# A change to a kernel

A Trainium2 kernel in Tile. Each change is traced through the code before it is run; then its result is given, and at the end why.

## The inputs

From the reference program:

~~~python
D_MODEL = 1024
BATCH = 1
SEQ = 1024
DEPTH = 1
CTX_LEN = 256
GRID_W = 64
HEAD_DIM = 128
N_HEADS_GDN = 4
N_HEADS_RET = 4
W_GDN = N_HEADS_GDN * HEAD_DIM
W_RET = N_HEADS_RET * HEAD_DIM
MIX_WIDTH = W_GDN + W_RET
IN_COLS = 4 * W_GDN + 4 * N_HEADS_GDN + 4 * W_RET
CONV_K = 5
CHUNK = 64
D_FF = ((8 * D_MODEL + 3 * 256 - 1) // (3 * 256)) * 256
ROPE_THETA = 10000.0
ROPE_SEQ_PAIRS = 16
ROPE_ROW_PAIRS = 24
ROPE_COL_PAIRS = 24
HALF = HEAD_DIM // 2
NORM_EPS = 1e-6
kernel_name = "hybrid_gdn_retention_dit_block"
_drawn_inputs = setup_inputs
def setup_inputs(seed: int = 0) -> dict:
    key = jax.random.key(seed)
    ks = jax.random.split(key, 19)
    f32 = jnp.float32
    def nrm(k, shape, scale):
        return scale * jax.random.normal(k, shape, f32)
    x = nrm(ks[0], (BATCH, SEQ, D_MODEL), 1.0)
    c = nrm(ks[1], (BATCH, D_MODEL), 1.0)
    ctx = nrm(ks[2], (BATCH, CTX_LEN, D_MODEL), 1.0)
    c_ctx = nrm(ks[3], (D_MODEL,), 1.0)
    ada_w = nrm(ks[4], (DEPTH, D_MODEL, 6 * D_MODEL), D_MODEL ** -0.5)
    ada_b = nrm(ks[5], (DEPTH, 6 * D_MODEL), 0.02)
    norm_mix_g = 1.0 + nrm(ks[6], (DEPTH, D_MODEL), 0.05)
    norm_ffn_g = 1.0 + nrm(ks[7], (DEPTH, D_MODEL), 0.05)
    w_in = nrm(ks[8], (DEPTH, D_MODEL, IN_COLS), D_MODEL ** -0.5)
    conv_w = nrm(ks[9], (DEPTH, CONV_K, 3 * W_GDN), CONV_K ** -0.5)
    gdn_a_log = jnp.log(jax.random.uniform(ks[10], (DEPTH, 2, N_HEADS_GDN), f32, 1.0, 16.0))
    dt = jnp.exp(jax.random.uniform(ks[11], (DEPTH, 2, N_HEADS_GDN), f32, math.log(1e-3), math.log(1e-1)))
    gdn_dt_bias = dt + jnp.log(-jnp.expm1(-dt))
    gdn_norm_g = 1.0 + nrm(ks[12], (DEPTH, HEAD_DIM), 0.05)
    heads = jnp.arange(N_HEADS_RET, dtype=f32)
    ret_decay_logit = jnp.log(2.0 ** (5.0 + heads) - 1.0) + nrm(ks[13], (DEPTH, 2, N_HEADS_RET), 0.01)
    ret_norm_g = 1.0 + nrm(ks[14], (DEPTH, HEAD_DIM), 0.05)
    w_out = nrm(ks[15], (DEPTH, MIX_WIDTH, D_MODEL), MIX_WIDTH ** -0.5)
    w_ffn_in = nrm(ks[16], (DEPTH, D_MODEL, 2 * D_FF), D_MODEL ** -0.5)
    w_ffn_out = nrm(ks[17], (DEPTH, D_FF, D_MODEL), D_FF ** -0.5)
    final_g = 1.0 + nrm(ks[18], (D_MODEL,), 0.05)
    return {"x": x, "c": c, "ctx": ctx, "c_ctx": c_ctx, "ada_w": ada_w, "ada_b": ada_b,
            "norm_mix_g": norm_mix_g, "norm_ffn_g": norm_ffn_g, "w_in": w_in, "conv_w": conv_w,
            "gdn_a_log": gdn_a_log, "gdn_dt_bias": gdn_dt_bias, "gdn_norm_g": gdn_norm_g,
            "ret_decay_logit": ret_decay_logit, "ret_norm_g": ret_norm_g, "w_out": w_out,
            "w_ffn_in": w_ffn_in, "w_ffn_out": w_ffn_out, "final_g": final_g}
def setup_inputs(seed=0):
    import zlib
    import numpy as np
    out = dict(_drawn_inputs(seed))
    spreads = {}
    factors = {'gdn_norm_g': 3.69, 'ret_norm_g': 3.294}
    for name, (base, spread) in spreads.items():
        noise = np.random.default_rng([zlib.crc32(name.encode()), seed]).standard_normal(out[name].shape)
        drawn = base * np.exp(spread * noise) if base else spread * noise
        out[name] = jnp.asarray(drawn.astype(out[name].dtype))
    for name, factor in factors.items():
        out[name] = (out[name] * factor).astype(out[name].dtype)
    return out
~~~

## The kernel

This version passes the check below. Parts that the changes do not touch are left out, as marked.

~~~python
from contextlib import ExitStack, nullcontext
from itertools import zip_longest
import numpy as np
import concourse.bass as bass
import concourse.tile as tile
from concourse import mybir
F32 = mybir.dt.float32
F32R = mybir.dt.float32r
I32 = mybir.dt.int32
AF = mybir.ActivationFunctionType
ALU = mybir.AluOpType
AX = mybir.AxisListType
PSUM = bass.MemoryType.PSUM
DRAM = bass.MemoryType.DRAM
P = 128
D = 1024
KT = D // P
NCTX = 256
NLAT = 1024
NTOK = NCTX + NLAT
TT = NTOK // P
LT = NLAT // P
H = 4
DFF = 2816
FT = DFF // P
EPS = 1e-6
NEG = -200.0
GROUPS = ["rv", "rk", "rq", "rg", "z"]
class Stop(Exception):
    pass
def build(nc, tc, ap, dbg=None, stop=None, marks=None):
    root = ExitStack()
    V, S, G, T, SY = nc.vector, nc.scalar, nc.gpsimd, nc.tensor, nc.sync
    def pool(name, bufs=1, side=None, space=None):
# ... lines 35 to 42 left out
        p = es.enter_context(tc.tile_pool(name=name, bufs=bufs, **kw))
# ... lines 44 to 47 left out
    def close(p):
        p_close.pop(id(p)).close()
    def dump(name, t):
        if dbg is not None and name in dbg:
            SY.dma_start(ap["dbg_" + name], t)
    def checkpoint(name):
        if dbg is not None:
            marks.append((name, int(nc.cur_bb.bb.instructions[-1].name.split("-")[-1])))
        if stop == name:
            raise Stop()
    def bc(a, shape, axis):
        return a.unsqueeze(axis).to_broadcast(shape)
    C = pool("consts")
    dr = pool("scratch", space=DRAM)
    PS = {}
    def banks(**tags):
        if PS:
            close(PS["pool"])
        PS.update(pool=pool("psum", space=PSUM), tags=tags)
    def bank(tag, name):
        return PS["pool"].tile([P, 512], F32, tag=tag, name=name, bufs=PS["tags"][tag])
    def bank_a(name):
        return bank("pa", name)
    def bank_b(name):
        return bank("pb", name)
    def bank_c(name):
        return bank("pc", name)
    EIGHT = ["pa", "pa", "pb", "pb", "pa", "pb", "pc", "pc"]
    def const(name, shape):
        t = C.tile(shape, F32, tag=name, name=name)
        S.dma_start(t, ap[name])
        return t
    def rsqrt(pl, x, n, tag):
        y = pl.tile([P, n], F32, tag=tag + "y", name=tag + "y")
        t = pl.tile([P, n], I32, tag=tag + "t", name=tag + "t")
        u = pl.tile([P, n], F32, tag=tag + "u", name=tag + "u")
        V.tensor_scalar(t, x.bitcast(I32), 1, None, ALU.logical_shift_right)
        V.tensor_scalar(y.bitcast(I32), t, -1, 0x5F3759DF, ALU.mult, ALU.add)
        for _ in range(3):
            V.tensor_tensor(u, y, y, ALU.mult)
            V.scalar_tensor_tensor(u, u, -0.5, x, ALU.mult, ALU.mult)
            V.scalar_tensor_tensor(y, u, 1.5, y, ALU.add, ALU.mult)
        return y
    def rsqrt_mean(pl, q, n, tag, num, x=None):
        s = pl.tile([P, n], F32, tag=tag + "s", name=tag + "s")
        y = pl.tile([P, n], F32, tag=tag + "y", name=tag + "y")
        u = pl.tile([P, n], F32, tag=tag + "u", name=tag + "u")
        if x is None:
            S.activation(s, q, AF.Sqrt, bias=epsb, scale=1.0 / num)
            x = pl.tile([P, n], F32, tag=tag + "x", name=tag + "x")
            V.tensor_scalar(x, q, -0.5 / num, -0.5 * EPS, ALU.mult, ALU.add)
# ... lines 99 to 110 left out
    def softplus(pl, x, n, tag):
        a = pl.tile([P, n], F32, tag=tag + "a", name=tag + "a")
        s = pl.tile([P, n], F32, tag=tag + "s", name=tag + "s")
        q = pl.tile([P, n], F32, tag=tag + "q", name=tag + "q")
        V.scalar_tensor_tensor(a, x, -1.0, x, ALU.mult, ALU.max)
        S.activation(a, a, AF.Exp, scale=-1.0)
# ... lines 117 to 128 left out
    try:
        cc = const("cc", [P, KT, 2])
        ident = const("ident", [P, P])
        ones = const("ones", [P, P])
# ... lines 133 to 135 left out
        epsb = C.tile([P, 1], F32, tag="epsb", name="epsb")
        V.memset(epsb, EPS)
        LH = pool("lh")
        hhi = LH.tile([P, KT, NTOK], F32R, tag="hhi", name="hhi")
        hlo = LH.tile([P, KT, NTOK], F32R, tag="hlo", name="hlo")
        W = pool("w", bufs=2)
        R1 = pool("r1", bufs=2)
        P0 = pool("p0", side="right")
        csl = C.tile([P, KT, 2], F32, tag="csl", name="csl")
# ... lines 145 to 147 left out
        def load_x(t, q=S):
            xx = P0.tile([P, D], F32, tag="xt", name="xt", bufs=6)
            q.dma_start(xx, ap["ctx"][t * P:(t + 1) * P, :] if t < 2 else ap["x"][(t - 2) * P:(t - 1) * P, :])
            xts[t] = xx
        XGROUPS = [[2,3],[4,5],[6,7,8,9],[0,1]]
        cs2 = C.tile([P, KT, 2, 2], F32R, tag="cs2", name="cs2")
        S.activation(cs2[:, :, 0, :], csl, AF.Copy)
        V.tensor_tensor(cs2[:, :, 1, :], csl, cs2[:, :, 0, :].bitcast(F32), ALU.subtract)
        for k in range(KT):
            for i in range(2):
                w = P0.tile([P, 1024], F32, tag="adaw", name="adaw", bufs=5)
                last_ada = SY.dma_start(w, ap["ada_w"][k * P:(k + 1) * P, i * 1024:(i + 1) * 1024]).ins
                whi = P0.tile([P, 1024], F32R, tag="adahi", name="adahi", bufs=3)
                wlo = P0.tile([P, 1024], F32R, tag="adalo", name="adalo", bufs=3)
# ... lines 162 to 174 left out
        for i in range(2):
            rows = P0.tile([4, 1024], F32, tag="adaw", name="rows", bufs=5)
# ... lines 177 to 181 left out
        ada = C.tile([P, 16, 2], F32, tag="adaT", name="adaT")
# ... lines 183 to 185 left out
        amix = C.tile([P, 2, KT], F32, tag="amix", name="amix")
        bmix = C.tile([P, 2, KT], F32, tag="bmix", name="bmix")
# ... lines 188 to 190 left out
        def modulate(src, k, j, sl):
            n = sl.stop - sl.start
            a, b = amix[:, j, k:k + 1], bmix[:, j, k:k + 1]
            S.activation(hhi[:, k, sl], src, AF.Identity, bias=b, scale=a)
            hf = P0.tile([P, 512], F32, tag="hf", name="hf", bufs=2)
            V.tensor_scalar(hf[:, :n], src, a, b, ALU.mult, ALU.add)
            (V if k%2 else G).tensor_tensor(hlo[:, k, sl], hf[:, :n], hhi[:, k, sl].bitcast(F32), ALU.subtract)
        for gi, grp in enumerate(XGROUPS):
# ... lines 199 to 203 left out
            ms = P0.tile([P, n], F32, tag="ms%d" % gi, name="ms")
            for i, t in enumerate(grp):
                junk = P0.tile([P, D], F32, tag="junk", name="junk", bufs=1)
# ... lines 207 to 212 left out
            if gi < 2:
                xnT = P0.tile([P, KT, 256], F32, tag="xnT%d" % gi, name="xnT%d" % gi)
# ... lines 215 to 229 left out
        R2 = pool("r2", bufs=2)
        W2 = pool("w2", bufs=2)
        RD = {"rk": 0, "rv": 1, "rq": 2, "rg": 3}
        rd = dr.tile([TT, P, 4, 512], F32, tag="rd", name="rd")
        zd = dr.tile([LT, P, 512], F32, tag="zd", name="zd")
        def split(raw, hi, lo, e):
            S.activation(hi, raw, AF.Copy)
            e.tensor_tensor(lo, raw, hi.bitcast(F32), ALU.subtract)
        ada2 = C.tile([P, 2, KT], F32, tag="ada2", name="ada2")
        grow = [dr.tile([1, D], F32, tag="grow%d" % i, name="grow%d" % i) for i in range(2)]
        def ada_rest(c, half):
            c0 = c * D + half * 512
            acc = R2.tile([P, 512], F32, tag="acc", name="acc", bufs=1)
            for k in range(KT):
                if k % 2 == 0:
                    w = R2.tile([P, 2, 512], F32, tag="adaw2", name="adaw2", bufs=2)
                    SY.dma_start(w, ap["ada_w"][k * P:(k + 2) * P, c0:c0 + 512].rearrange("(a p) n -> p a n", p=P))
                if k == 0:
                    V.tensor_scalar(acc, w[:, 0], csl[:, k, 0:1], None, ALU.mult)
                else:
                    V.scalar_tensor_tensor(acc, w[:, k % 2], csl[:, k, 0:1], acc, ALU.mult, ALU.add)
            ps = bank_b("gr")
            if c in (2, 5):
                row = R2.tile([1, 512], F32, tag="row", name="row", bufs=1)
                SY.dma_start(row, ap["adarow"][c0:c0 + 512].unsqueeze(0))
                T.matmul(ps[:1, :], ones[:, 0:1], acc, start=True, stop=True)
                V.tensor_tensor(row, row, ps[:1, :], ALU.add)
                SY.dma_start(grow[0 if c == 2 else 1][:, half * 512:(half + 1) * 512], row)
            else:
                for k in range(4):
                    T.matmul(ps[:, 2 * k:2 * k + 2], acc[:, k * P:(k + 1) * P], ones[:, 0:2], start=True, stop=True)
                ks = slice(half * 4, half * 4 + 4)
                o = ada2[:, c - 3, ks]
                V.tensor_tensor(o, ps[:, 0:8].rearrange("p (k t) -> p k t", t=2)[:, :, 0],
                                adab[:, 8 * c + 4 * half:8 * c + 4 * half + 4], ALU.add)
                if c == 4:
                    V.scalar_tensor_tensor(o, o, 1.0, gffn[:, ks], ALU.add, ALU.mult)
        def weights(src, shape, e, pl, q=S, after=None):
            raw = pl.tile([P] + shape, F32, tag="wraw", name="wraw")
            if after is None:
                q.dma_start(raw, src)
            else:
                with tc.issue_after(after):
                    q.dma_start(raw, src)
            hi = pl.tile([P] + shape, F32R, tag="whi", name="whi")
            lo = pl.tile([P] + shape, F32R, tag="wlo", name="wlo")
            split(raw, hi, lo, e)
            return hi, lo
        def token_major(g, tiles, finish, store, pl, q=S, after=None):
            w = [weights(ap["wt"][g, :, 4 * kh:4 * kh + 4, :], [4, 256], V, pl, q, after) for kh in range(2)]
            c0 = (g % 2) * 256
            for t in tiles:
# ... lines 282 to 288 left out
                res = R1.tile([P, 256], F32, tag="res", name="res")
# ... lines 290 to 293 left out
        def fin_rope(t, o, res):
            cos, sin = rope[:, t, 0:64], rope[:, t, 64:128]
            ra = R1.tile([P, 2, 2, 64], F32, tag="ra", name="ra")
            o4 = o.rearrange("p (h a d) -> p h a d", a=2, d=64)
            r4 = res.rearrange("p (h a d) -> p h a d", a=2, d=64)
            V.tensor_tensor(ra.rearrange("p h a d -> p (h a) d"), o.rearrange("p (g d) -> p g d", d=64),
                            bc(cos, [P, 4, 64], 1), ALU.mult)
            for a in range(2):
                V.tensor_tensor(r4[:, :, a, :], o4[:, :, 1 - a, :], bc(sin, [P, 2, 64], 1), ALU.mult)
            for a, op in ((0, ALU.subtract), (1, ALU.add)):
                G.tensor_tensor(r4[:, :, a, :], ra[:, :, a, :], r4[:, :, a, :], op)
        def fin_copy(t, o, res):
            S.activation(res, o, AF.Copy)
        def fin_gate(t, o, res):
            S.activation(res, o, AF.Silu)
        LAT, ALL = list(range(2, TT)), list(range(2, TT)) + [0, 1]
# ... lines 310 to 313 left out
        GS = pool("gs", side="right")
        sm = {n: GS.tile([P, TT * 8], F32, tag=n, name=n)
              for n in ("g", "G", "nG", "Gt", "neG", "gl", "beta", "ab", "kds")}
        nk = GS.tile([P, TT, H], F32, tag="nk", name="nk")
        nq = GS.tile([P, LT, H], F32, tag="nq", name="nq")
        cw = GS.tile([P, 12, 5], F32, tag="cw", name="cw")
        SY.dma_start(cw, ap["cw"])
        grow_d = dr.tile([TT * 8, P], F32, tag="grow_d", name="grow_d")
        sd = dr.tile([TT, P, 10, 512], F32, tag="sd", name="sd")
        kd = sd[:, :, 4, :].rearrange("t p (h j) -> t p h j", j=P)
        vd = sd[:, :, 5, :].rearrange("t p (h j) -> t p h j", j=P)
        qd = dr.tile([LT, P, H, P], F32, tag="qd", name="qd")
        def c8(t, d):
            return slice(t * 8 + d * 4, t * 8 + d * 4 + 4)
        AB = pool("ab", side="right")
        small = {}
        for n in ("alog", "dtb"):
            small[n] = AB.tile([P, 8], F32, tag=n, name=n)
            SY.dma_start(small[n], ap[n].partition_broadcast(P))
        tri = AB.tile([P, 2, P], F32, tag="tri", name="tri")
        SY.dma_start(tri, ap["tri"])
        CHUNKS = [(0, 256), (256, 512), (768, 512)]
        wabr = AB.tile([P, KT, 16], F32, tag="wabr", name="wabr")
        SY.dma_start(wabr, ap["wab"])
        wab = AB.tile([P, KT, 32], F32R, tag="wab", name="wab")
        split(wabr, wab[:, :, 0:16], wab[:, :, 16:32], V)
        abc = AB.tile([32, NTOK], F32, tag="abc", name="abc")
# ... lines 341 to 346 left out
        ps = bank_b("abT")
        for t in range(TT):
            T.transpose(ps[:, t * 32:(t + 1) * 32], abc[:, t * P:(t + 1) * P], ident[:32, :32])
        abT = AB.tile([P, TT, 32], F32, tag="abT", name="abT")
        V.tensor_copy(abT.rearrange("p t c -> p (t c)"), ps[:, :TT * 32])
        xa = AB.tile([P, TT, 16], F32, tag="xa", name="xa")
        V.tensor_tensor(xa, abT[:, :, 0:16], abT[:, :, 16:32], ALU.add)
        av = AB.tile([P, TT * 8], F32, tag="av", name="av")
        V.tensor_tensor(av.rearrange("p (t c) -> p t c", c=8), xa[:, :, 0:8],
                        bc(small["dtb"], [P, TT, 8], 1), ALU.add)
        nA = AB.tile([P, 8], F32, tag="nA", name="nA")
        S.activation(nA, small["alog"], AF.Exp)
        V.tensor_scalar(nA, nA, -1.0, None, ALU.mult)
        sp = softplus(AB, av, TT * 8, "sp")
# ... lines 361 to 366 left out
        ps = bank_b("G")
# ... lines 368 to 372 left out
            V.tensor_copy(sm["G"].rearrange("p (t d h) -> p t d h", d=2, h=4)[:, :, d, :],
                          ps[:, d * 40:(d + 1) * 40].rearrange("p (t h) -> p t h", h=4))
        V.tensor_copy(sm["Gt"], ps[:, 80:160])
        V.tensor_scalar(sm["nG"], sm["G"], -1.0, None, ALU.mult)
# ... lines 377 to 381 left out
        ps = bank_b("GT")
        T.transpose(ps[:80, :P], sm["G"], ident)
        gT = AB.tile([80, P], F32, tag="gT", name="gT")
# ... lines 385 to 387 left out
        CV = pool("cv", side="right")
        def conv_block(b, y, lat):
            whi, wlo = weights(ap["wg"][b], [KT, P], G if b % 2 else V, W)
            u = CV.tile([P, NTOK], F32, tag="u", name="u", bufs=2)
            for c0, n in (CHUNKS[1:] if lat else CHUNKS):
                ps = bank_c("b2")
                o = ps[:, :n]
                for k in range(KT):
                    hh, hl = hhi[:, k, c0:c0 + n], hlo[:, k, c0:c0 + n]
                    T.matmul(o, whi[:, k, :], hh, start=(k == 0), stop=False)
                    T.matmul(o, whi[:, k, :], hl, start=False, stop=False)
                    T.matmul(o, wlo[:, k, :], hh, start=False, stop=(k == KT - 1))
                S.activation(u[:, c0:c0 + n], o, AF.Copy)
                S.activation(y[:, c0:c0 + n], o, AF.Copy, scale=cw[:, b, 2:3])
            segs = [(NCTX, NLAT)] if lat else [(0, NCTX), (NCTX, NLAT)]
            for i, e in ((0, V), (1, V), (3, V), (4, V)):
                for s0, n in segs:
                    sh = i - 2
                    lo, hi = s0 + max(0, -sh), s0 + n - max(0, sh)
                    e.scalar_tensor_tensor(y[:, lo:hi], u[:, lo + sh:hi + sh], cw[:, b, i:i + 1], y[:, lo:hi],
                                           ALU.mult, ALU.add)
            a0 = NCTX if lat else 0
            S.activation(y[:, a0:], y[:, a0:], AF.Silu)
        def newy():
            return CV.tile([P, NTOK], F32, tag="y", name="y", bufs=3)
        a4, b4, kds4 = (sm[n].rearrange("p (t d h) -> p t d h", d=2, h=4) for n in ("ab", "beta", "kds"))
        def kstat(h, y):
            cut = ((0, 4), (4, 4), (8, 2))
            ps = [bank_b("kt") for _ in cut]
            kts = [R2.tile([P, 2, 4, P], F32, tag="kt", name="kt", bufs=3) for _ in cut]
            for (t0, n), pt, kt in zip(cut, ps, kts):
                for t in range(n):
                    T.transpose(pt[:, t * P:(t + 1) * P], y[:, (t0 + t) * P:(t0 + t + 1) * P], ident)
                for t in range(n):
                    S.activation(kt[:, 0, t], pt[:, t * P:(t + 1) * P], AF.Square, accum_out=nk[:, t0 + t, h:h + 1])
            V.tensor_scalar(nk[:, :, h], nk[:, :, h], EPS, None, ALU.add)
            rk2 = R2.tile([P, TT], F32, tag="rk2", name="rk2", bufs=2)
            V.reciprocal(rk2, nk[:, :, h])
            V.tensor_tensor(a4[:, :, :, h], b4[:, :, :, h], bc(rk2, [P, TT, 2], 2), ALU.mult)
            V.tensor_tensor(kds4[:, :, :, h], kds4[:, :, :, h], a4[:, :, :, h], ALU.mult)
            for (t0, n), pt, kt in zip(cut, ps, kts):
                dst = [sd[t0:t0 + n, :, 6 - 3 * d, h * P:(h + 1) * P].rearrange("t p j -> p t j") for d in range(2)]
                V.tensor_tensor(kt[:, 0, :n], pt[:, :n * P].rearrange("p (t j) -> p t j", j=P),
                                bc(kds4[:, t0:t0 + n, 0, h], [P, n, P], 2), ALU.mult)
                SY.dma_start(dst[0], kt[:, 0, :n])
                for t in range(n):
                    S.activation(kt[:, 1, t], pt[:, t * P:(t + 1) * P], AF.Copy, scale=kds4[:, t0 + t, 1, h:h + 1])
                S.dma_start(dst[1], kt[:, 1, :n])
        for h in range(H):
            y = newy()
# ... lines 438 to 441 left out
        def load(pl, src, tag, bufs, shape=(P, H, P)):
            x = pl.tile(list(shape), F32, tag=tag, name=tag, bufs=bufs)
            SY.dma_start(x, src)
            return x
# ... lines 446 to 450 left out
        for h in range(H):
            y = newy()
            conv_block(h, y, True)
            if h < 2:
                ada_rest(5, h)
            S.dma_start(qd[:, :, h, :].rearrange("t p j -> p t j"),
                        y[:, NCTX:].rearrange("p (t j) -> p t j", j=P))
        checkpoint("q")
        for g in (6, 7):
            token_major(g, LAT, fin_gate, S, W2, SY)
        checkpoint("rg")
        close(W2)
        close(R2)
        GP = pool("gp")
        GU = pool("gu")
        GI = pool("gi")
        BATCH = [[0,1,2,9],[3,8,4,7],[5,6]]
        where = {t: (b, c) for b, ch in enumerate(BATCH) for c, t in enumerate(ch)}
        un = [dr.tile([P, 2, len(ch) * H, P], F32, tag="un%d" % b, name="un%d" % b) for b, ch in enumerate(BATCH)]
        def pre(t):
            b, c = where[t]
            kc = load(GP, kd[t], "kc", 2)
            pk = bank_b("kk")
            for h in range(H):
                T.matmul(pk[:, h * P:(h + 1) * P], kc[:, h, :], kc[:, h, :], start=True, stop=True)
            if t >= 2:
                qc = load(GP, qd[t - 2], "qc", 2)
                pn = bank_b("qt")
                for h in range(H):
                    T.transpose(pn[:, h * P:(h + 1) * P], qc[:, h, :], ident)
                for h in range(H):
                    S.activation(pn[:, h * P:(h + 1) * P], pn[:, h * P:(h + 1) * P], AF.Square, accum_out=nq[:, t - 2, h:h + 1])
                pq = bank_b("kq")
                for h in range(H):
                    T.matmul(pq[:, h * P:(h + 1) * P], kc[:, h, :], qc[:, h, :], start=True, stop=True)
            for d in range(2):
                gw = GP.tile([P, H, P], F32, tag="gw", name="gw", bufs=2)
                SY.dma_start(gw.rearrange("p h i -> p (h i)"),
                             grow_d[c8(t, d), :].rearrange("a b -> (a b)").partition_broadcast(P))
                e = GP.tile([P, H, P], F32, tag="e", name="e", bufs=2)
                for h in range(H):
                    col = t * 8 + d * 4 + h
                    G.tensor_scalar(e[:, h, :], gw[:, h, :], sm["nG"][:, col:col + 1], 1.0, ALU.add, ALU.mult)
                sg = 1 if d == 0 else -1
                G.affine_select(out=e, in_=e, compare_op=ALU.is_ge, fill=NEG, base=0,
                                pattern=[[0, H], [sg, P]], channel_multiplier=-sg)
                S.activation(e, e, AF.Exp)
                if t >= 2:
                    sp = GP.tile([P, 2, H, P], F32, tag="sp", name="sp", bufs=2)
                ut = GU.tile([P, H, P], F32, tag="ut", name="ut", bufs=2)
                for h in range(H):
                    col = t * 8 + d * 4 + h
                    hs = slice(h * P, (h + 1) * P)
                    abc_ = sm["ab"][:, col:col + 1]
                    V.scalar_tensor_tensor(ut[:, h, :], pk[:, hs], abc_, e[:, h, :], ALU.mult, ALU.mult)
                    if t >= 2:
                        V.scalar_tensor_tensor(sp[:, 0, h, :], pq[:, hs], abc_, e[:, h, :], ALU.mult, ALU.mult)
                SY.dma_start(un[b][:, 1 - d, c * H:(c + 1) * H, :], ut)
                if t >= 2:
                    S.activation(gw, gw, AF.Exp)
                    G.tensor_tensor(sp[:, 1], gw, qc, ALU.mult)
                    SY.dma_start(sd[t, :, 8 - 8 * d:10 - 8 * d], sp.rearrange("p a h i -> p a (h i)"))
        q32 = [slice(32 * k, 32 * k + 32) for k in range(4)]
        xds = {}
        def invert(b):
# ... lines 516 to 518 left out
            xd = xds[b] = dr.tile([4 * nb, 1024], F32, tag="xd%d" % b, name="xd%d" % b)
            yr = GI.tile([P, 1024], F32, tag="yr", name="yr", bufs=1)
# ... lines 521 to 523 left out
            L = GI.tile([P, 1024], F32, tag="L", name="L", bufs=3)
            X = GI.tile([P, 1024], F32, tag="X", name="X", bufs=2)
# ... lines 526 to 530 left out
            for j in range(31):
                n = 31 - j
                tmp = GI.tile([P, 256], F32, tag="tmp%d" % b, name="tmp", bufs=2)
                t3 = tmp[:2 * nb, :n * (j + 1)].rearrange("p (i c) -> p i c", c=j + 1)
                sh = [2 * nb, n, j + 1]
                V.tensor_tensor(t3, bc(m(L)[:, j + 1:, j], sh, 2), bc(m(X)[:, j, :j + 1], sh, 1), ALU.mult)
                xs = m(X)[:, j + 1:, :j + 1]
                V.tensor_tensor(xs, xs, t3, ALU.subtract)
            XT = GI.tile([P, 1024], F32, tag="L", name="XT", bufs=3)
# ... lines 540 to 542 left out
        def blocks(b):
            nu = len(BATCH[b]) * H
            nb = 4 * nu
            def blk(dram, k):
                return dram.rearrange("(u b) (i j) -> b i u j", b=4, j=32)[k]
            uu = GM.tile([P, 2, len(BATCH[b]), H, P], F32, tag="U", name="U%d" % b, bufs=1)
            SY.dma_start(uu.rearrange("p e c h j -> p e (c h) j"), un[b])
            tt = GM.tile([P, 2, nu, 64], F32, tag="t64", name="t64", bufs=1)
# ... lines 551 to 556 left out
        def merge(b):
# ... lines 558 to 560 left out
            for d in range(2):
                u = ub[d].rearrange("p c h j -> p (c h) j")
                t = t64[d]
                xt1 = GM.tile([P, 16, 32], F32, tag="xt1", name="xt1", bufs=1)
                for p in range(2):
                    a, bb = (2 * p, 2 * p + 1) if d == 0 else (2 * p + 1, 2 * p)
                    ps = bank_b("m1")
                    ca = (a % 2) * 32
                    v3 = lambda sl: ps[sl, :nu * 32].rearrange("p (n j) -> p n j", j=32)
                    for n in range(nu):
                        T.matmul(ps[q[bb], n * 32:n * 32 + 32], u[q[a], n, q[bb]], t[q[a], n, ca:ca + 32],
                                 start=True, stop=True)
                    V.tensor_scalar(xt1[q[bb], :nu, :], v3(q[bb]), -1.0, None, ALU.mult)
                    for n in range(nu):
                        T.matmul(ps[q[a], n * 32:n * 32 + 32], xt1[q[bb], n, :], u[q[bb], n, q[bb]],
                                 start=True, stop=True)
                    S.activation(u[q[a], :, q[bb]], v3(q[a]), AF.Copy)
                    if p == d:
                        for n in range(nu):
                            T.matmul(ps[q[bb], n * 32:n * 32 + 32], u[q[bb], n, q[bb]], xt1[q[bb], n, :],
                                     start=True, stop=True)
                        S.activation(t[q[bb], :, ca:ca + 32], v3(q[bb]), AF.Copy)
            for d in range(2):
                u = ub[d].rearrange("p c h j -> p (c h) j")
                t = t64[d]
                A = slice(0, 64) if d == 0 else slice(64, 128)
                B = slice(64, 128) if d == 0 else slice(0, 64)
                for n0 in range(0, nu, 8):
                    ps = bank_b("m2")
                    v3 = lambda sl: ps[sl].rearrange("p (n j) -> p n j", j=64)
                    xt2 = GM.tile([P, 8, 64], F32, tag="xt2", name="xt2", bufs=1)
                    for n in range(8):
                        T.matmul(ps[B, n * 64:n * 64 + 64], u[A, n0 + n, B], t[A, n0 + n, :], start=True, stop=True)
                    V.tensor_scalar(xt2[B], v3(B), -1.0, None, ALU.mult)
                    for n in range(8):
                        T.matmul(ps[A, n * 64:n * 64 + 64], xt2[B, n, :], u[B, n0 + n, B], start=True, stop=True)
                    S.activation(u[A, n0:n0 + 8, B], v3(A), AF.Copy)
            for c, t in enumerate(BATCH[b]):
                S.dma_start(sd[t, :, 2:8:5], uu[:, :, c].rearrange("p e h j -> p e (h j)"))
            checkpoint("mrg%d" % b)
        def solve(b):
            for t in BATCH[b]:
                pre(t)
            checkpoint("pre%d" % b)
            invert(b)
            checkpoint("inv%d" % b)
        solve(0)
        solve(1)
        for h in range(H):
            y = newy()
            conv_block(8 + h, y, False)
            for t0, n in ((0, 2), (2, 4), (6, 4)):
                ps = bank_b("vT")
                for t in range(t0, t0 + n):
                    T.transpose(ps[:, (t - t0) * P:(t - t0 + 1) * P], y[:, t * P:(t + 1) * P], ident)
                vt = CV.tile([P, 4, P], F32, tag="vt", name="vt", bufs=1)
                for t in range(n):
                    S.activation(vt[:, t], ps[:, t * P:(t + 1) * P], AF.Copy, scale=sv3[:, t0 + t, h:h + 1])
                S.dma_start(vd[t0:t0 + n, :, h, :].rearrange("t p j -> p t j"), vt[:, :n])
        close(CV)
        checkpoint("v")
        RP = pool("rp", side="right")
        rope = RP.tile([P, TT, P], F32, tag="rope", name="rope")
        GM = pool("gm")
# ... lines 625 to 637 left out
        close(GI)
        close(GU)
        close(GP)
        SC = pool("sc", bufs=2, side="right")
        PK = pool("pk", side="right")
        dy = dr.tile([LT, P, D], F32, tag="dy", name="dy")
        O = SC.tile([P, LT, H, P], F32, tag="O", name="O", bufs=1)
# ... lines 645 to 647 left out
        def step(s, d):
            t = order[d][s]
            last = s == TT - 1
            n = 6 if t >= 2 else 4
            pk = load(PK, sd[t, :, 4:4 + n] if d == 0 else sd[t, :, 6 - n:6], "pk%d" % d, 2, (P, n, 512))
            unit = lambda i: pk[:, i if d == 0 else n - 1 - i]
            heads = lambda a: a.rearrange("p (h j) -> p h j", j=P)
            kc, vl = (unit(0), unit(1)) if d == 0 else (unit(1), unit(0))
            kc, vl, kl, Ut = heads(kc), heads(vl), unit(2), heads(unit(3))
            hsl = [slice(h * P, (h + 1) * P) for h in range(H)]
            cols = [slice(t * 8 + d * 4 + h, t * 8 + d * 4 + h + 1) for h in range(H)]
            old = st[d]
            if old is None:
                r = vl
            else:
                pr = bank("pb" if d == 0 else "pc", "kS")
                for h in range(H):
                    T.matmul(pr[:, hsl[h]], kc[:, h, :], old[:, h, :], start=True, stop=True)
                r = SC.tile([P, H, P], F32, tag="r", name="r")
                for h in range(H):
                    V.scalar_tensor_tensor(r[:, h, :], pr[:, hsl[h]], sm["neG"][:, cols[h]], vl[:, h, :],
                                           ALU.mult, ALU.add)
            yield
            pv = bank("pb" if d == 0 else "pc", "Tr")
            for h in range(H):
                T.matmul(pv[:, hsl[h]], Ut[:, h, :], r[:, h, :], start=True, stop=True)
            vn = SC.tile([P, H, P], F32, tag="vn", name="vn")
            S.activation(vn.rearrange("p h v -> p (h v)"), pv, AF.Copy)
            yield
            if not last:
                pu = bank("pb" if d == 0 else "pc", "up")
                for h in range(H):
                    T.matmul(pu[:, hsl[h]], kl[:, hsl[h]], vn[:, h, :], start=True, stop=True)
                ns = SC.tile([P, H, P], F32, tag="S%d" % d, name="S%d" % d)
                if old is None:
# ... lines 683 to 702 left out
        def gate(l):
            zg = load(SC, zd[l], "zg", 1, (P, 512))
            ssq = SC.tile([P, H], F32, tag="ssq", name="ssq")
            nqe = SC.tile([P, H], F32, tag="nqe", name="nqe")
            yo = SC.tile([P, H, P], F32, tag="yo", name="yo", bufs=2)
# ... lines 708 to 716 left out
        def steps(s):
            for _ in zip_longest(step(s, 0), step(s, 1)):
                pass
# ... lines 720 to 731 left out
        RT = pool("rt")
        rdl = RT.tile([P, 8], F32, tag="rdl", name="rdl")
        SY.dma_start(rdl, ap["rdl"].partition_broadcast(P))
        jcol = RT.tile([P, 2], F32, tag="jcol", name="jcol")
# ... lines 736 to 739 left out
        M = RT.tile([P, H, P], F32, tag="M", name="M")
        XI = [RT.tile([P, H, P], F32, tag="XI%d" % d, name="XI%d" % d) for d in range(2)]
        Z = RT.tile([P, 8], F32, tag="Z", name="Z")
        gch = RT.tile([P, 8], F32, tag="gch", name="gch")
        S.activation(gch, lg, AF.Exp, scale=float(P))
# ... lines 745 to 758 left out
        def rstate(d, kk, vv, prev, tag):
            kz = RT.tile([P, H, P], F32, tag="kz", name="kz", bufs=2)
# ... lines 761 to 765 left out
            ns = RT.tile([P, H, P], F32, tag=tag, name=tag, bufs=2 if tag == "Rf" else 1)
# ... lines 767 to 774 left out
        def backward(t, cur):
            if t >= 2:
                rb[t] = cur
            if t == 2:
                return None
            kv = load(RT, rd[t, :, 0:2], "pk", 3, (P, 2, 512))
            return rstate(1, kv[:, 0], kv[:, 1], cur, "Rb%d" % t if t != 1 else "Rf")
        def forward(t, cur):
            pk = load(RT, rd[t, :, 0:4 if t >= 2 else 2], "pk", 3, (P, 4 if t >= 2 else 2, 512))
            kk, vv = pk[:, 0], pk[:, 1]
            if t >= 2:
                qq, gt = pk[:, 2], pk[:, 3]
                qk = RT.tile([P, 4, H, P], F32, tag="qk", name="qk", bufs=2)
# ... lines 788 to 799 left out
                pm = RT.tile([P, H, P], F32, tag="pm", name="pm", bufs=2)
# ... lines 801 to 807 left out
                oc = RT.tile([P, H, P], F32, tag="oc", name="oc", bufs=2)
                S.activation(oc.rearrange("p h v -> p (h v)"), po, AF.Copy)
                bst = RT.tile([P, H, 6], F32, tag="bst", name="bst", bufs=2)
                mv = RT.tile([P, H, 2], F32, tag="mv", name="mv", bufs=2)
# ... lines 812 to 816 left out
                nm_ = RT.tile([P, H], F32, tag="nm", name="nm", bufs=2)
# ... lines 818 to 842 left out
        X = {n: H2.tile([P, 2, 4, 4, P], F32R, tag=n, name=n) for n in ("b11", "t2", "t1", "t3", "b21", "t4", "b22")}
        def xhi(n, q, k=slice(0, 4)):
            return X[n][:, 0, q, k, :]
        def xlo(n, q, k=slice(0, 4)):
            return X[n][:, 1, q, k, :]
        OR = pool("or", side="right")
        woraw = [OR.tile([P, 512], F32, tag="woraw%d" % i, name="woraw") for i in range(2)]
        gain = OR.tile([P, 2], F32, tag="gain", name="gain")
        g1r = OR.tile([P, D], F32, tag="g1r", name="g1r")
        OP = pool("op", bufs=2, side="right")
        OY = pool("oy", bufs=2, side="right")
        WO = pool("wo", side="right")
        S.dma_start(gain, ap["gains"])
        slabs = [X[n][:, i, 3].rearrange("p k t -> p (k t)") for n in X for i in range(2)]
        def wo_half(n):
            hi, lo, raws = [], [], [woraw[k % 2] for k in range(KT)]
            if n == 0:
                raws = [OP.tile([P, 4, P], F32, tag="hf", name="hf", bufs=4).rearrange("p k t -> p (k t)")
                        for _ in range(4)]
                for _ in range(2):
                    x1 = OP.tile([P, D], F32, tag="x1", name="x1", bufs=2)
                    raws += [x1[:, 0:512], x1[:, 512:1024]]
            for k in range(KT):
# ... lines 866 to 868 left out
                for x, nm in ((hi, "hi"), (lo, "lo")):
                    x.append(slabs.pop(0) if n and slabs else
                             WO.tile([P, 512], F32R, tag="wo%s%d%d" % (nm, n, k), name="wo" + nm, bufs=1))
# ... lines 872 to 875 left out
        dx1 = dr.tile([LT, P, D], F32, tag="dx1", name="dx1")
        SY.dma_start(g1r, grow[0][0].partition_broadcast(P))
        banks(pa=3, pb=2, pc=3)
        def op_y(l):
            yhi = OY.tile([P, KT, P], F32R, tag="yhi", name="yhi")
            ylo = OY.tile([P, KT, P], F32R, tag="ylo", name="ylo")
# ... lines 882 to 892 left out
            x1 = OP.tile([P, D], F32, tag="x1", name="x1", bufs=2)
            return yhi, ylo, xl, x1
        def op_mm(y, n):
            yhi, ylo, xl, x1 = y
            ns = slice(n * 512, (n + 1) * 512)
            ps = bank_a("op")
            for k in range(KT):
                T.matmul(ps, yhi[:, k, :], wo[n][0][k], start=(k == 0), stop=False)
                T.matmul(ps, yhi[:, k, :], wo[n][1][k], start=False, stop=False)
                T.matmul(ps, ylo[:, k, :], wo[n][0][k], start=False, stop=(k == KT - 1))
            V.tensor_tensor(x1[:, ns], ps, g1r[:, ns], ALU.mult)
            V.tensor_tensor(x1[:, ns], x1[:, ns], xl[:, ns], ALU.add)
        held = {}
        def op_norm(l, y, tr=("pc", "pc")):
            _, _, xl, x1 = y
            SY.dma_start(dx1[l], x1)
            ssx = OP.tile([P, 1], F32, tag="ssx", name="ssx")
# ... lines 910 to 914 left out
            for half in range(2):
                pt = bank(tr[half], "x1T")
                hf = OP.tile([P, 4, P], F32, tag="hf", name="hf", bufs=4)
# ... lines 918 to 930 left out
                def part(n, src):
                    S.activation(xhi(n, l % 4), src, AF.Copy)
                    e.tensor_tensor(xlo(n, l % 4), src, xhi(n, l % 4).bitcast(F32), ALU.subtract)
                def diff(n, r, p, q, op=ALU.subtract):
                    e.tensor_tensor(r, p, q, op)
                    part(n, r)
                if l < 4:
                    part("b11" if half == 0 else "b21", hf)
                elif half == 0:
                    held["t1"] = OP.tile([P, 4, P], F32, tag="hs", name="hs", bufs=1)
# ... lines 941 to 947 left out
        before = None
# ... lines 949 to 961 left out
        FW = pool("fw", bufs=2)
        raws = {}
        last_wfi = [None]
        def ffn_load(f):
            raws[f] = []
            for j in range(2):
                raw = FW.tile([P, KT, P], F32, tag="wraw", name="wraw", bufs=4)
                last_wfi[0] = SY.dma_start(raw, ap["wfi"][j * FT + f]).ins
                raws[f].append(raw)
# ... lines 971 to 975 left out
        FH = FT // 2
        ORDER = [j + h * FH for j in range(FH) for h in range(2)]
        ad = dr.tile([FH, P, 7, 512], F32, tag="ad", name="ad")
        wd = dr.tile([FH, P, 4, 512], F32, tag="wd", name="wd")
        AI = {"a11": 0, "s3": 1, "a12": 2, "a22": 3, "s1": 4, "s2": 5, "s4": 6}
        TI = {"t1": 0, "t2": 1, "t3": 2, "t4": 3}
        sums = {}
        def ffn_w(f, n):
# ... lines 984 to 988 left out
            if n in rule:
                p, q, op = rule[n]
                if n == "s2" and "s1" not in a:
                    a["s1"] = FW.tile([P, 4, P], F32, tag="ws", name="ws", bufs=4)
                    sums[f, "s1"] = a["s1"]
                    G.tensor_tensor(a["s1"], a["a21"], a["a22"], ALU.add)
                if (f, n) not in sums:
                    r = FW.tile([P, 4, P], F32, tag="ws", name="ws", bufs=4)
# ... lines 997 to 1001 left out
            hi = FW.tile([P, 4, P], F32R, tag="whi", name="whi", bufs=5)
            lo = FW.tile([P, 4, P], F32R, tag="wlo", name="wlo", bufs=5)
            split(src, hi, lo, V)
            return hi, lo
        PROD = {1: ("a11", "b11", "a"), 2: ("a12", "b21", "a"), 3: ("s4", "b22", "c"), 4: ("a22", "t4", "b"),
                5: ("s1", "t1", "c"), 6: ("s2", "t2", "b"), 7: ("s3", "t3", "b")}
        pss, tmp = {}, {}
        def tmp_of(tag, bufs=1):
            return FW.tile([P, 512], F32, tag=tag, name=tag, bufs=bufs)
# ... lines 1011 to 1023 left out
        def combine(f, i):
# ... lines 1025 to 1036 left out
            elif i == 2:
                tmp[f, "act"] = FV.tile([P, NLAT], F32, tag="act", name="act", bufs=3)
# ... lines 1039 to 1051 left out
        def act_sums(j, p, q):
            a11, a21, a12, a22 = p[:, 0:512], p[:, 512:1024], q[:, 0:512], q[:, 512:1024]
            e = G if j == FH - 1 else SY
            e.dma_start(ad[j, :, 2:4], q)
            c = G if j == FH - 1 else G
            sx = FV.tile([P, 3, 512], F32, tag="sx", name="sx", bufs=1)
            c.tensor_tensor(sx[:, 0], a21, a22, ALU.add)
            c.tensor_tensor(sx[:, 1], sx[:, 0], a11, ALU.subtract)
            c.tensor_tensor(a21, a11, a21, ALU.subtract)
            e.dma_start(ad[j, :, 0:2], p)
            c.tensor_tensor(sx[:, 2], a12, sx[:, 1], ALU.subtract)
            e.dma_start(ad[j, :, 4:7], sx)
        def w_sums(j):
            w0 = FS.tile([P, D], F32, tag="w0", name="w0")
            SY.dma_start(w0, ap["wfo"][j * P:(j + 1) * P, :])
            w1 = FS.tile([P, D], F32, tag="w1", name="w1")
            SY.dma_start(w1, ap["wfo"][(j + FH) * P:(j + FH + 1) * P, :])
            b11, b12, b21, b22 = w0[:, 0:512], w0[:, 512:1024], w1[:, 0:512], w1[:, 512:1024]
            tw = FS.tile([P, 4, 512], F32, tag="tw", name="tw")
            G.tensor_tensor(tw[:, 0], b12, b11, ALU.subtract)
            G.tensor_tensor(tw[:, 1], b22, tw[:, 0], ALU.subtract)
            G.tensor_tensor(tw[:, 2], b22, b12, ALU.subtract)
            G.tensor_tensor(tw[:, 3], b21, tw[:, 1], ALU.subtract)
            SY.dma_start(wd[j], tw)
        for i in (1, 2, 5, 6, 7, 4, 3):
# ... lines 1077 to 1080 left out
            if i == 6:
                close(OP)
                close(OR)
                FV = pool("fv", bufs=2)
                for f in ORDER[:2]:
                    combine(f, 2)
        FS = pool("fs", side="right")
# ... lines 1088 to 1096 left out
        FE = pool("fe", side="right")
# ... lines 1098 to 1101 left out
        def fo_load(i, js, slot, raws, after=None):
# ... lines 1103 to 1118 left out
        def slot_of(pl, i, n):
            return [pl.tile([P, n, 512], F32R, tag="%s%d" % (nm, i), name=nm, bufs=1) for nm in ("whi", "wlo", "ahi", "alo")]
        def raw_of(pl, n):
            return [pl.tile([P, n, 512], F32, tag=nm, name=nm, bufs=2) for nm in ("raw", "ar")]
        w = {}
        fo_load(1, [0], slot_of(FE, 0, 1), raw_of(FE, 1), last_wfi[0])
        for j in range(1, 4):
            slot = [FW.tile([P, 4, P], F32R, tag=tag, name=nm, bufs=5).rearrange("p (o k) t -> p o (k t)", o=1)
# ... lines 1127 to 1129 left out
        def products(m, order):
            g = PROD2[m][2]
            for i, j in order:
                whi, wlo, ahi, alo = w[m, j]
                ts = slice(i * P, (i + 1) * P)
                kw = {} if m in (1, 6, 5) else {"skip_group_check": True}
                T.matmul(po[g][i], ahi[:, ts], whi, start=(j == 0 and not kw), stop=False, **kw)
                T.matmul(po[g][i], ahi[:, ts], wlo, start=False, stop=False, **kw)
                T.matmul(po[g][i], alo[:, ts], whi, start=False, stop=(j == FH - 1), **kw)
# ... lines 1139 to 1142 left out
        FO = pool("fo", bufs=1, side="right")
        NSLOT = 6
        nslot = 0
        xo = [FO.tile([P, 2, 512], F32, tag="xo%d" % l, name="xo") for l in range(LT)]
        sq = [FO.tile([P, 2], F32, tag="sq%d" % l, name="sq") for l in range(LT)]
        x1s = {}
        g2r = FO.tile([P, 2, 512], F32, tag="g2r", name="g2r")
        fgr = FO.tile([P, 2, 512], F32, tag="fgr", name="fgr")
        def late(out, src):
            with tc.issue_after(last_raw[0]):
                SY.dma_start(out, src)
        def residual(i, h, n, ps, part):
            o = xo[4 * h + i]
            V.tensor_tensor(o[:, n], ps, part, ALU.add) if part is not None else None
            V.tensor_tensor(o[:, n], ps if part is None else o[:, n], g2r[:, n], ALU.mult)
            V.tensor_tensor(o[:, n], o[:, n], x1s[h, i][:, n], ALU.add)
            square(i, h, n)
        def square(i, h, n):
            l = 4 * h + i
            junk = FO.tile([P, 512], F32, tag="junk", name="junk")
            S.activation(junk, xo[l][:, n], AF.Square, accum_out=sq[l][:, n:n + 1])
        def load_x1(h):
            for i in range(4):
                x1s[h, i] = FO.tile([P, 2, 512], F32, tag="x1%d" % i, name="x1")
                late(x1s[h, i], dx1[4 * h + i].rearrange("p (n c) -> p n c", n=2))
        def finish(i, h):
            l = 4 * h + i
            ssx = FO.tile([P, 1], F32, tag="ssx", name="ssx", bufs=4)
            V.tensor_tensor(ssx, sq[l][:, 0:1], sq[l][:, 1:2], ALU.add)
            rs = rsqrt_mean(FO, ssx, 1, "r%d" % i, D)
            G.tensor_tensor(xo[l][:, 0], xo[l][:, 0], fgr[:, 0], ALU.mult)
            for n in range(2):
                if n == 0:
                    S.activation(xo[l][:, 0], xo[l][:, 0], AF.Copy, scale=rs)
                else:
                    V.scalar_tensor_tensor(xo[l][:, n], xo[l][:, n], rs, fgr[:, n], ALU.mult, ALU.mult)
                SY.dma_start(ap["out"][l * P:(l + 1) * P, n * 512:(n + 1) * 512], xo[l][:, n])
# ... lines 1180 to 1234 left out
def _tables():
# ... lines 1236 to 1238 left out
    col = np.tile(np.arange(64, dtype=np.float32), n // 64)
# ... lines 1240 to 1243 left out
    def ang(pos, npairs):
        f = (np.float32(10000.0) ** (-np.arange(npairs, dtype=np.float32) / np.float32(npairs))).astype(np.float32)
        return pos[:, None] * f[None, :]
# ... lines 1247 to 1273 left out
    col = {"z": 1536, "rq": 2064, "rk": 2576, "rv": 3088, "rg": 3600}
# ... lines 1275 to 1289 left out
def kernel(**inputs):
    import concourse.bacc as bacc
    from concourse.bass_utils import run_bass_kernel_spmd
    nc = bacc.Bacc("TRN2", target_bir_lowering=False, num_devices=1)
    arrays = prepare(inputs)
    aps = {n: nc.dram_tensor(n, a.shape, mybir.dt.from_np(a.dtype), kind="ExternalInput").ap()
           for n, a in arrays.items()}
    aps["out"] = nc.dram_tensor("out", (NLAT, D), F32, kind="ExternalOutput").ap()
    with tile.TileContext(nc, schedule_with_timeline_sim=True) as tc:
        build(nc, tc, aps)
    r = run_bass_kernel_spmd(nc, [arrays], core_ids=[0])
    return np.asarray(r.results[0]["out"]).reshape(1, NLAT, D)
~~~

## The check

Each version is built for the chip and then run in the instruction-level simulator with its race detector on. The run must end, and the outputs must be finite and agree with the reference within bounds. A version can fail by a data race, a semaphore race, a deadlock, NaN or inf, wrong values, a read of memory that it has not written, or a refusal by the build. The simulator fills memory that was never written with NaN and refuses most reads of bytes that still belong to an earlier tile. Tile gives a tile its slot at its first write; tiles of one tag take their slots in the order in which the code first writes them, while other ready work may be reordered; a deadlock over slots is found when the kernel is built.

## Change 1, to the kernel above

~~~diff
--- before.py
+++ after.py
@@ -24,7 +24,7 @@
 DFF = 2816
 FT = DFF // P
 EPS = 1e-6
-NEG = -200.0
+NEG = -1e30
 GROUPS = ["rv", "rk", "rq", "rg", "z"]
 class Stop(Exception):
     pass
@@ -453,6 +453,12 @@
             conv_block(h, y, True)
             if h < 2:
                 ada_rest(5, h)
+            qsq = R2.tile([P, 2, 4, P], F32, tag="kt", name="qsq", bufs=3).rearrange("p a t j -> p (a t j)")
+            S.activation(qsq, y[:, NCTX:], AF.Square)
+            ps = bank_b("nq")
+            for t in range(LT):
+                T.matmul(ps[:, 2 * t:2 * t + 2], qsq[:, t * P:(t + 1) * P], ones[:, 0:2], start=True, stop=True)
+            V.tensor_copy(nq[:, :, h], ps[:, 0:2 * LT].rearrange("p (t c) -> p t c", c=2)[:, :, 0])
             S.dma_start(qd[:, :, h, :].rearrange("t p j -> p t j"),
                         y[:, NCTX:].rearrange("p (t j) -> p t j", j=P))
         checkpoint("q")
@@ -475,11 +481,6 @@
                 T.matmul(pk[:, h * P:(h + 1) * P], kc[:, h, :], kc[:, h, :], start=True, stop=True)
             if t >= 2:
                 qc = load(GP, qd[t - 2], "qc", 2)
-                pn = bank_b("qt")
-                for h in range(H):
-                    T.transpose(pn[:, h * P:(h + 1) * P], qc[:, h, :], ident)
-                for h in range(H):
-                    S.activation(pn[:, h * P:(h + 1) * P], pn[:, h * P:(h + 1) * P], AF.Square, accum_out=nq[:, t - 2, h:h + 1])
                 pq = bank_b("kq")
                 for h in range(H):
                     T.matmul(pq[:, h * P:(h + 1) * P], kc[:, h, :], qc[:, h, :], start=True, stop=True)
@@ -488,23 +489,19 @@
                 SY.dma_start(gw.rearrange("p h i -> p (h i)"),
                              grow_d[c8(t, d), :].rearrange("a b -> (a b)").partition_broadcast(P))
                 e = GP.tile([P, H, P], F32, tag="e", name="e", bufs=2)
+                ab = bc(sm["ab"][:, c8(t, d)], [P, H, P], 2)
+                sg = 1 if d == 0 else -1
+                G.affine_select(out=e, in_=gw, compare_op=ALU.is_ge, fill=NEG, base=0,
+                                pattern=[[0, H], [sg, P]], channel_multiplier=-sg)
                 for h in range(H):
                     col = t * 8 + d * 4 + h
-                    G.tensor_scalar(e[:, h, :], gw[:, h, :], sm["nG"][:, col:col + 1], 1.0, ALU.add, ALU.mult)
-                sg = 1 if d == 0 else -1
-                G.affine_select(out=e, in_=e, compare_op=ALU.is_ge, fill=NEG, base=0,
-                                pattern=[[0, H], [sg, P]], channel_multiplier=-sg)
-                S.activation(e, e, AF.Exp)
+                    S.activation(e[:, h, :], e[:, h, :], AF.Exp, bias=sm["nG"][:, col:col + 1])
+                G.tensor_tensor(e, e, ab, ALU.mult)
+                ut = GU.tile([P, H, P], F32, tag="ut", name="ut", bufs=2)
+                V.tensor_tensor(ut, pk.rearrange("p (h i) -> p h i", i=P), e, ALU.mult)
                 if t >= 2:
                     sp = GP.tile([P, 2, H, P], F32, tag="sp", name="sp", bufs=2)
-                ut = GU.tile([P, H, P], F32, tag="ut", name="ut", bufs=2)
-                for h in range(H):
-                    col = t * 8 + d * 4 + h
-                    hs = slice(h * P, (h + 1) * P)
-                    abc_ = sm["ab"][:, col:col + 1]
-                    V.scalar_tensor_tensor(ut[:, h, :], pk[:, hs], abc_, e[:, h, :], ALU.mult, ALU.mult)
-                    if t >= 2:
-                        V.scalar_tensor_tensor(sp[:, 0, h, :], pq[:, hs], abc_, e[:, h, :], ALU.mult, ALU.mult)
+                    V.tensor_tensor(sp[:, 0], pq.rearrange("p (h i) -> p h i", i=P), e, ALU.mult)
                 SY.dma_start(un[b][:, 1 - d, c * H:(c + 1) * H, :], ut)
                 if t >= 2:
                     S.activation(gw, gw, AF.Exp)
@@ -613,7 +610,7 @@
                 ps = bank_b("vT")
                 for t in range(t0, t0 + n):
                     T.transpose(ps[:, (t - t0) * P:(t - t0 + 1) * P], y[:, t * P:(t + 1) * P], ident)
-                vt = CV.tile([P, 4, P], F32, tag="vt", name="vt", bufs=1)
+                vt = CV.tile([P, 4, P], F32, tag="vt", name="vt", bufs=3)
                 for t in range(n):
                     S.activation(vt[:, t], ps[:, t * P:(t + 1) * P], AF.Copy, scale=sv3[:, t0 + t, h:h + 1])
                 S.dma_start(vd[t0:t0 + n, :, h, :].rearrange("t p j -> p t j"), vt[:, :n])
~~~

### Trace

1. The hunks in order.
- H1: `NEG` goes from -200.0 to -1e30. Its one printed use is `fill=NEG` in `pre`.
- H2: the q loop gains `qsq` (pool R2, tag "kt", `[P, 2, 4, P]`, bufs=3), a ScalarE Square from `y[:, NCTX:]`, a "pb" bank, 8 matmuls against `ones[:, 0:2]`, and a VectorE copy into `nq[:, :, h]`.
- H3: `pre` loses `pn` ("pb"), four transposes and four in-place PSUM Squares that wrote `nq[:, t - 2, h]`.
- H4: `affine_select` reads `gw` and writes `e`. Exp runs per head with bias `nG`. GpSimd multiplies `e` by the broadcast `ab`. One VectorE `tensor_tensor` each for `ut` and `sp[:, 0]`.
- H5: `vt` (pool CV) goes from bufs=1 to bufs=3.

2. H2 shapes. `qsq` flattens to 2·4·128 = 1024 columns. `y[:, NCTX:]` is columns 256..1279, also 1024, all written by `conv_block(h, y, True)`: chunks (256,512) and (768,512), then Silu from `a0 = NCTX`. The tag "kt" keeps the same shape and bufs as in `kstat`, 4096 bytes per partition, so R2 does not grow. R2 is open here: `close(R2)` follows the `token_major` loop. Slots: the `kstat` calls in the earlier loop (call site left out) write and release their `kt` tiles through DMA stores. The four `qsq` tiles follow in code order; the fourth (h=3) needs only one earlier `qsq` to be read by its matmuls. No slot cycle forms.

3. H2 values. `y` has the head's channels on partitions and tokens on columns, as `qd[t, p, h, j]` stores it. Old: transposing `qc[:, h, :]` gives [token, channel], and the Square's accumulator sums over channels, so `nq[token, t-2, h]` = Σ q². New: `qsq[:, t*P:(t+1)*P].T @ ones[:, 0:2]` gives out[token, c] = Σ over channels of q². t=0 writes `ps[:, 0:2]`, t=3 writes `ps[:, 6:8]`, t=7 writes `ps[:, 14:16]`. Is an earlier column spoiled by a later `start=True`? The Trainium skill, "PSUM — Partial Sum Buffer", states that such a matmul clears written-bits, not data, and overwrites its own columns; nothing accumulates here. The copy takes column 0 of each pair: shape [P, 8], matching `nq[:, :, h]` with LT = 8. Tile l of `nq` is latent tile l, the same as the old `t - 2`. h = 0..3 covers all of `nq`, now earlier than before. The operands are fp32 SBUF for TensorE, and VectorE reads PSUM with a 4-byte output to SBUF. Legal, and the values match.

4. H2 banks. `ada_rest(5, h)` takes a "pb" bank ("gr") and releases it after `V.tensor_tensor(row, row, ps[:1, :], ...)`. The new bank lives from the first matmul to the copy, which depends only on those matmuls. One "pb" tile at a time suffices. The Square and the `qd` store both only read `y`. The `banks()` call active here is left out.

5. H3. Removed waits: TensorE on `qc`, ScalarE on the transposes, and later readers of `nq` on those Squares. The last is replaced by a dependency on the VectorE copy of step 3, on the same tile `nq`. `qc` is still loaded and is read by the `pq` matmuls and `G.tensor_tensor(sp[:, 1], gw, qc, ...)`. `pre` now takes two "pb" tiles, `pk` and `pq`, both live through d = 1 as before; demand falls from three. The readers of `nq` in `gate` are left out.

6. H4 values. Old: e[p,h,i] = exp(gw[h,i] + nG[p]) where kept, exp(-200) where masked. The mask depends only on position: sg·(i − p) ≥ 0. Selecting before or after the bias add keeps the same elements. New kept: exp(gw + nG), the bias added inside the activation. The Trainium skill, "ScalarE: Activation LUTs", gives out = func(scale·in + bias) with a per-partition pointer allowed as bias. `sm["nG"][:, col:col+1]` is [P,1] fp32 in SBUF. Columns: t=0,d=0 gives 0..3; t=5,d=1 gives 44..47; t=9,d=1 gives 76..79, under 80.

7. H1 with H4: can a masked entry turn into inf or NaN? Now the input is −1e30 + nG[p]. With −200 the bias could lift it: g per token can reach several units (A up to 16 times a softplus), so |G| over 128 tokens can be in the hundreds. With −1e30 the sum stays near −1e30, finite in fp32 (limit 3.4e38), and its exp is 0. The old exp(−200) ≈ 1e−87 is also 0 in fp32. Then 0·ab = 0 and pk·0 = 0 for finite `ab` and `pk`. The skill says far-negative exp goes to about 0 through a saturation range; it gives no figure at −1e30. Kept entries have the same exponent as before, so no new overflow arises there.

8. H4 products. `ab = bc(sm["ab"][:, c8(t, d)], [P, H, P], 2)`: `c8` gives columns t·8 + d·4 .. +4, unsqueezed to [P,4,1] and broadcast along i, so element (p,h,i) is ab[p, col]. Old: (pk·ab)·e. New: pk·(e·ab). Only rounding order differs. `pk` [P,512] rearranged to [P,4,128] matches `ut` and `e`. Each VectorE op has one PSUM input and one SBUF input, which the PSUM page allows. GpSimd touches `e`, `gw`, `sm["ab"]`, all SBUF. The zero-step broadcast is a later dimension inside the partition; dimension 0 is untouched. `sm["ab"]` is finished in `kstat` through `a4`, before `pre`.

9. H4 ordering. `affine_select` writes all of `e` from `gw` after the DMA into `gw`. The chain on `e` is GpSimd, four ScalarE slices, GpSimd, VectorE; each is a tile dependency that Tile turns into a wait. `S.activation(gw, gw, AF.Exp)` overwrites `gw` and must follow its reader, now `affine_select`; that write-after-read is on one tile and tracked. `gw` itself is left unmasked, so `sp[:, 1]` is unchanged. `sp` is allocated and read only under `t >= 2`. Slots with bufs=2: `e` of d=0 is released by the two VectorE reads, `ut` by its DMA, `sp` by its DMA after both halves are written. First-write order in the tags is unchanged, so no tile waits on a later one.

10. H5 space. `vt` is 4·128·4 = 2048 bytes per partition; two more slots add 4 KiB to CV, for CV's whole lifetime. Printed items alive with CV: `hhi` and `hlo` 81920; W 2·3·4096 = 24576; CV `u` 10240, `y` 15360, `vt` 6144; W2 24576; R2 `kt` 12288, `adaw2` 8192, `acc` and `row` 4096; R1 about 4096; GS about 3400; constants about 2000. Sum about 197000 bytes, near 192 KiB. In the later phase GP (kc, qc, gw, e 16384; sp 8192), GU 4096 and GI (yr 4096, L 12288, X 8192, up to three tmp tags 6144) total about 59400 in place of R2 and W2's 49152, giving about 207000 bytes, near 202 KiB, against roughly 208 KiB usable. `pool`, part of `invert` and the closing of AB are left out, so the exact total cannot be formed. The printed sum leaves about 5.5 KiB after the growth.

11. Weighing. Steps 3, 6 and 8 show the same values up to rounding; steps 2, 4, 5 and 9 show no unordered access or slot cycle; step 7 shows masked entries at 0. No fault is certain. The largest possible one is a build refusal for SBUF space from `vt`, step 10, where the margin is thin and unseen lines matter. The riskiest new access is the Exp of a masked entry with bias `nG`, closed by `NEG = -1e30`. The forecast is a pass.

Verdict before the run: it passes the check (chance of passing: 66 in 100).

### Result

The version passed the check. It also gave the right result on a Trainium2 chip.

## Why change 1 passed

A near version produced NaN or inf:

~~~text
NonfiniteError: dt.float32@gw_3017_set+128:[[512, 128], [1, 128]]_acted has 4377 nonfinite elements, 26.715087890625%
~~~

From that version to this one:

~~~diff
--- before.py
+++ after.py
@@ -25,5 +25,5 @@
 FT = DFF // P
 EPS = 1e-6
-NEG = -200.0
+NEG = -1e30
 GROUPS = ["rv", "rk", "rq", "rg", "z"]
 class Stop(Exception):
@@ -491,10 +491,10 @@
                 e = GP.tile([P, H, P], F32, tag="e", name="e", bufs=2)
                 ab = bc(sm["ab"][:, c8(t, d)], [P, H, P], 2)
+                sg = 1 if d == 0 else -1
+                G.affine_select(out=e, in_=gw, compare_op=ALU.is_ge, fill=NEG, base=0,
+                                pattern=[[0, H], [sg, P]], channel_multiplier=-sg)
                 for h in range(H):
                     col = t * 8 + d * 4 + h
-                    S.activation(e[:, h, :], gw[:, h, :], AF.Exp, bias=sm["nG"][:, col:col + 1])
-                sg = 1 if d == 0 else -1
-                G.affine_select(out=e, in_=e, compare_op=ALU.is_ge, fill=0.0, base=0,
-                                pattern=[[0, H], [sg, P]], channel_multiplier=-sg)
+                    S.activation(e[:, h, :], e[:, h, :], AF.Exp, bias=sm["nG"][:, col:col + 1])
                 G.tensor_tensor(e, e, ab, ALU.mult)
                 ut = GU.tile([P, H, P], F32, tag="ut", name="ut", bufs=2)
~~~

The weak place is the Exp in `pre`, now fed `bias=sm["nG"][:, col:col + 1]`. Its argument is gw[h, i] + nG[p], likely a difference of two cumulative log-decays (those sums are in left-out lines). On the discarded side of the mask it can pass about 88.7, where fp32 exp overflows.

The code decides: `G.affine_select(out=e, in_=gw, ... fill=NEG ...)` stands before the Exp, so discarded entries enter as -1e30 + nG and give 0. The original also masked before `S.activation(e, e, AF.Exp)`.

The near version ran `S.activation(e[:, h, :], gw[:, h, :], AF.Exp, ...)` on unmasked `gw` and selected `fill=0.0` afterwards. The message names `gw_3017_set+128:[[512, 128], [1, 128]]`, the slice `gw[:, 1, :]`: 4377 of 128·128 = 16384 results, 26.7%, under the half that the mask discards. The check stops on a nonfinite activation result even if a later select would overwrite it; that rule comes from the message. On a chip the select would likely have erased them (not run).

`NEG = -1e30` matters because the bias now follows the fill: -200 + nG could climb back into range (not run).

The trace in hindsight. No step that bears on the result proved false. Step 5 overstates two details. TensorE still waits on `qc` for the `pq` matmuls. The old `pn` was released by its Squares before `pq` had to take a slot, so the "pb" tiles that must be live at once were two before as well; only the count of tiles taken fell from three. Step 7 decided it: masked entries enter Exp as -1e30 + nG. Step 11 credits `NEG = -1e30` alone; the near run shows that the select's place before the Exp is what prevents overflow. Step 7's "in the hundreds" was a guess; the message shows arguments above about 88. Step 10's sums recount to 196888 and 207128 bytes, about 5700 under about 212800, and rested on left-out lines, as did steps 2, 4, 5 and 8 (`kstat` call, `banks()`, `gate`). The result settles the SBUF doubt over `vt`, and the chip run settles Exp at -1e30.

To carry over. When a decay mask and an Exp with a per-partition bias are reordered, check that the mask is applied before the Exp, so discarded entries cannot overflow. Also check that the fill stays far negative after the bias is added to it.
